# A change to a kernel

A Trainium2 kernel in Tile. Each change is traced through the code before it is run; then its result is given, and at the end why.

## The inputs

From the reference program:

~~~python
D_MODEL = 1024
BATCH = 1
SEQ = 512
DEPTH = 2
HEAD_DIM = 64
N_HEADS = D_MODEL // HEAD_DIM
BRANCH_WIDTH = N_HEADS * HEAD_DIM
N_MIXERS = 2
DILATED_PAIRS = ((128, 1), (512, 4), (2048, 16))
N_DIL_GROUPS = len(DILATED_PAIRS)
T5_BUCKETS = 32
T5_MAX_DISTANCE = 1024
GRID_W = 64
NA_ROWS = 8
NA_COLS = 16
NA_COL_BLOCK = 16
NA_SLAB = NA_COL_BLOCK + NA_COLS
RMS_EPS = 1e-6
NEG_INF = -1e30
N_A_LAYERS = (DEPTH + N_MIXERS - 1) // N_MIXERS
N_B_LAYERS = DEPTH // N_MIXERS
A_IN_COLS = N_DIL_GROUPS * 3 * BRANCH_WIDTH + BRANCH_WIDTH
B_IN_COLS = 4 * BRANCH_WIDTH
kernel_name = "hybrid_dilated_neighbourhood_encoder"
_drawn_inputs = setup_inputs
def setup_inputs(seed: int = 0) -> dict:
    key = jax.random.key(seed)
    ks = jax.random.split(key, 13)
    f32 = jnp.float32
    x = jax.random.normal(ks[0], (BATCH, SEQ, D_MODEL), f32)
    norm_gain = 1.0 + 0.02 * jax.random.normal(ks[1], (DEPTH, D_MODEL), f32)
    a_w_in = jax.random.normal(ks[2], (N_A_LAYERS, D_MODEL, A_IN_COLS), f32) * D_MODEL ** -0.5
    a_w_out = jax.random.normal(ks[3], (N_A_LAYERS, BRANCH_WIDTH, D_MODEL), f32) * BRANCH_WIDTH ** -0.5
    a_q_gain = 1.0 + 0.02 * jax.random.normal(ks[4], (N_A_LAYERS, N_DIL_GROUPS, HEAD_DIM), f32)
    a_k_gain = 1.0 + 0.02 * jax.random.normal(ks[5], (N_A_LAYERS, N_DIL_GROUPS, HEAD_DIM), f32)
    t5_bias = 0.1 * jax.random.normal(ks[6], (N_DIL_GROUPS * N_HEADS, T5_BUCKETS), f32)
    b_w_in = jax.random.normal(ks[7], (N_B_LAYERS, D_MODEL, B_IN_COLS), f32) * D_MODEL ** -0.5
    b_w_out = jax.random.normal(ks[8], (N_B_LAYERS, BRANCH_WIDTH, D_MODEL), f32) * BRANCH_WIDTH ** -0.5
    b_q_gain = 1.0 + 0.02 * jax.random.normal(ks[9], (N_B_LAYERS, HEAD_DIM), f32)
    b_k_gain = 1.0 + 0.02 * jax.random.normal(ks[10], (N_B_LAYERS, HEAD_DIM), f32)
    b_rpb = 0.1 * jax.random.normal(ks[11], (N_B_LAYERS, N_HEADS, 2 * NA_ROWS - 1, 2 * NA_COLS - 1), f32)
    return {"x": x, "norm_gain": norm_gain, "a_w_in": a_w_in, "a_w_out": a_w_out,
            "a_q_gain": a_q_gain, "a_k_gain": a_k_gain, "t5_bias": t5_bias,
            "b_w_in": b_w_in, "b_w_out": b_w_out, "b_q_gain": b_q_gain,
            "b_k_gain": b_k_gain, "b_rpb": b_rpb}
def setup_inputs(seed=0):
    import zlib
    import numpy as np
    out = dict(_drawn_inputs(seed))
    spreads = {}
    factors = {'norm_gain': 8.0,
     'a_q_gain': 8.0,
     'a_k_gain': 8.0,
     't5_bias': 8.0,
     'b_q_gain': 8.0,
     'b_k_gain': 8.0,
     'b_rpb': 7.248}
    for name, (base, spread) in spreads.items():
        noise = np.random.default_rng([zlib.crc32(name.encode()), seed]).standard_normal(out[name].shape)
        drawn = base * np.exp(spread * noise) if base else spread * noise
        out[name] = __import__('jax').numpy.asarray(drawn.astype(out[name].dtype))
    for name, factor in factors.items():
        out[name] = (out[name] * factor).astype(out[name].dtype)
    return out
~~~

## The kernel

This version passes the check below. Parts that the changes do not touch are left out, as marked.

~~~python
import math
from contextlib import ExitStack
from functools import partial
from itertools import chain, cycle, islice
import numpy as np
import concourse.bass as bass
import concourse.tile as tile
from concourse import mybir
from concourse.masks import make_identity
from concourse._compat import with_exitstack
F32 = mybir.dt.float32
F32R = mybir.dt.float32r
# ... lines 13 to 18 left out
P = 128
S = 512
D = 1024
DH = 64
NHC = 8
KT = 8
EPS = 1e-6
SCALE = DH ** -0.5
BIG = 1e30
EXT = S + 64
# ... lines 29 to 31 left out
PB = 4
# ... lines 33 to 52 left out
):
# ... lines 54 to 57 left out
    wp = ctx.enter_context(tc.tile_pool(name="wp", bufs=3))
    wk = ctx.enter_context(tc.tile_pool(name="wk", bufs=2))
    ps_acc = ctx.enter_context(tc.tile_pool(name="ps_acc", bufs=4, space=PSUM))
    ps_side = ctx.enter_context(tc.tile_pool(name="ps_side", bufs=4, space=PSUM))
    dr = ctx.enter_context(tc.tile_pool(name="dr", bufs=1, space=DRAM))
    def sb(t, off, dims):
        return bass.AP(t.tensor, t.offset + off, [t.ap[0]] + dims)
    mid_rc = lambda t: sb(t, 64, [[128, 3], [1, 8], [8, 16]])
    edge_rc = lambda t: sb(t, 0, [[448, 2], [1, 8], [8, 8]])
    mid_q = lambda t: sb(t, 0, [[128, 3], [16, 8], [1, 16]])
    edge_q = lambda t: sb(t, 384, [[64, 2], [8, 8], [1, 8]])
    mid_o = lambda t: sb(t, 64, [[128, 3], [16, 8], [1, 16]])
    edge_o = lambda t: sb(t, 0, [[448, 2], [8, 8], [1, 8]])
# ... lines 71 to 74 left out
    def bank(name):
        return ps_side.tile([P, 512], F32, tag="side", name=name)
    ident = cp.tile([P, P], F32, name="ident")
    make_identity(nc, ident)
    ones = wp.tile([P, S], F32R, tag="wh", name="ones", bufs=6)
# ... lines 80 to 87 left out
    y_d = dr.tile([P, NHC, S], F32, name="y_d")
# ... lines 89 to 99 left out
        for _ in range(3):
# ... lines 101 to 108 left out
    turn, pool = [0], [[2, 5]]
    def split(raw, n):
        h = wp.tile([P, 512], F32R, tag="wh", name="wh", bufs=6)[:, :n]
        l = wp.tile([P, 512], F32R, tag="wl", name="wl", bufs=5)[:, :n]
# ... lines 113 to 118 left out
    class Raw:
        def __init__(self, off, cols):
            self.off, self.cols, self.first, self.last, self.tile = off, cols, None, None, None
        def used(self, at):
            self.first = at if self.first is None else min(self.first, at)
            self.last = at if self.last is None else max(self.last, at)
    class Plan:
        def __init__(self):
            self.jobs, self.raws, self.sums = [], [], {}
        def raw(self, off, cols=1024):
            self.raws.append(Raw(off, cols))
            return self.raws[-1]
        def use(self, raw, n):
            step = 384 if n == 384 else 512
            for c in range(0, raw.cols, step):
                raw.used(len(self.jobs))
                self.jobs.append((raw, c, step, min(n, step)))
        def plain(self, off, n, ks):
            per = 1024 // n
            for k in range(0, ks, per):
                m = min(per, ks - k)
                self.use(self.raw(off + k * n, m * n), n)
        def sum(self, at, dst, a, b, eng):
            for raw in (dst, a, b):
                raw.used(at)
            self.sums.setdefault(at, []).append(lambda: eng.tensor_add(home(dst), a.tile, b.tile))
        def add(self, at, dst, off):
            dst.used(at)
            src = lambda: w[:, off : off + dst.cols]
            self.sums.setdefault(at, []).append(
                lambda: nc.gpsimd.dma_start(dst.tile, src(), accum_op=ALU.add)
            )
        def mixed(self, hc):
            b, j = hc * A_HC, len(self.jobs)
            b11, b21, b12, b22 = ([self.raw(b + 2048 * n + 1024 * i) for i in range(2)] for n in range(4))
# ... lines 154 to 167 stand in the diff
                due = max(0, raw.first - (0 if raw.off is None else ahead(raw)))
                if len(free) == SLOTS:
                    due = max(due, free.pop(0) + 1)
                assert due <= raw.first, (due, raw.first)
                free.append(raw.last)
                free.sort()
                at.setdefault(due, []).append(raw)
            return at
# ... lines 176 to 179 left out
    for hc in range(1, NHC):
        plan.mixed(hc)
    plan.plain((NHC - 1) * A_HC + 1024 * KT, 128, KT)
    plan.plain((NHC - 1) * A_HC + 1152 * KT, 128, KT)
    mixed_jobs = len(plan.jobs)
    def outs(b):
# ... lines 186 to 188 left out
    outs(A_OUT)
    for hc in range(NHC):
        plan.plain(B_IN + hc * B_HC, 384, KT)
        plan.plain(B_IN + hc * B_HC + 384 * KT, 128, KT)
    outs(B_OUT)
    def lead(raw):
        return 4 if raw.first < start_jobs else 12 if raw.first < mixed_jobs else 6
# ... lines 196 to 198 left out
            raw.tile = wp.tile([P, 1024], F32, tag="wraw", name="wraw", bufs=SLOTS)
        return raw.tile
    def load(raw):
# ... lines 202 to 204 left out
        dst, src = raw.tile[:, : raw.cols], w[:, raw.off : raw.off + raw.cols]
        if not begun:
            nc.sync.dma_start(dst[:, :512], src[:, :512])
            begun.append(load_x(1, 2))
            dst, src = dst[:, 512:], src[:, 512:]
# ... lines 210 to 214 left out
        for at, (raw, c, step, n) in enumerate(plan.jobs):
# ... lines 216 to 228 left out
    clock = [0.0]
    stamp = {("qk", -1): 0, ("w", -1): 0}
    stamp |= {("yb", -i, "y"): 0 for i in (1, 2, 3)}
    def matmul(o, l, r, share=1, **kw):
        cols = max(r.free_size() / 2.4, l.free_size() / 1.2)
        clock[0] += (cols if r.dtype == F32R else r.free_size() * 4 / 2.4 * l.free_size() / P) / share
        nc.tensor.matmul(o, l, r, **kw)
    def transpose(o, i):
        clock[0] += 109
        nc.tensor.transpose(o, i, ident)
# ... lines 239 to 242 left out
    def mm3_heads(os, lh, ll, rh, rl, last):
        for n, (l, r) in enumerate(((lh, rh), (lh, rl), (ll, rh))):
            for hd in range(2):
                hs = slice(64 * hd, 64 * hd + 64)
                matmul(os[hd], l(hs), r(hs), share=2, start=(n == 0), stop=(last and n == 2))
    timers = []
    def later_on(delay, job):
        timers.append((clock[0] + delay, job))
        timers.sort(key=lambda t: t[0])
# ... lines 252 to 258 left out
    def product(acc, stat, open_, evac, guard=None):
        if open_:
            acc += [ps_acc.tile([P, 512], F32, tag="acc", name="acc") for _ in range(2)]
# ... lines 262 to 273 left out
        acc = {i: ps_acc.tile([P, 512], F32, tag="acc", name="acc") for i in range(4)}
# ... lines 275 to 289 left out
    def project_t(acc):
        acc.append(ps_acc.tile([P, 512], F32, tag="acc", name="acc"))
# ... lines 292 to 295 left out
    def squares(v, ss, i, ns, on_act=True):
# ... lines 297 to 301 left out
        nc.vector.tensor_reduce(
            ss[:, i * ns : (i + 1) * ns], sq.rearrange("p (a b) -> p a b", b=64), axis=AX.X, op=ALU.add
        )
    later = []
    def head_norm(raw, ss, ns, held):
        rs = wk.tile([P, 32], F32, tag="rs", name="rs")
        rsqrt(nc.vector, rs[:, : 4 * ns], ss[:, : 4 * ns], 4 * ns, 1.0 / DH)
        def scale():
            for i in range(4):
# ... lines 311 to 313 left out
                if held:
                    tc.keep_in_program_order(m)
        if held:
            later.append(scale)
        else:
            scale()
    def transpose4(raw, c):
        tp = bank("tp")
# ... lines 322 to 335 stand in the diff
        pa = bank("pa")
        for t in range(4):
            matmul(pa[:, P * t : P * t + P], rs_n[:, t : t + 1].to_broadcast([P, P]), ident, start=True, stop=True)
# ... lines 339 to 341 left out
    pq = wk.tile([P, 4096], F32, tag="pt", name="pt", bufs=1)
    x_all = pq.rearrange("p (k t) -> p k t", k=KT)
    def load_x(k0, k1):
        nc.sync.dma_start(x_all[:, k0:k1, :], xt[:, k0:k1, :])
# ... lines 346 to 355 left out
    busy = bank("busy")
    for _ in range(9):
# ... lines 358 to 363 left out
    for i, (a, b) in enumerate(((0, 3), (1, 4), (2, 5), (6, 7))):
# ... lines 365 to 387 left out
    def mix():
        x11, x12, x21, x22 = (x_all[:, k : k + KH, t : t + H] for t in (0, H) for k in (0, KH))
        t = wk.tile([P, 2, KH, H], F32, tag="tr", name="mixed", bufs=1)
        a, b = t[:, 0], t[:, 1]
        def put(n, src, eng):
            nc.scalar.copy(mix_h[:, n], src)
            eng.tensor_sub(mix_l[:, n], src, mix_h[:, n].bitcast(F32))
# ... lines 395 to 410 left out
        oh = wk.tile([32, 896], F32, tag="k12", name="oh", bufs=1)
# ... lines 412 to 432 left out
    st = {}
    rk = wk.tile([P, 4096], F32, tag="rawk", name="rawk", bufs=1)
    def part(n, cols=512):
# ... lines 436 to 444 left out
        return wk.tile([P, 4, 512], F32, tag="rawq", name="rawq", bufs=1)
    def sums():
        return wk.tile([P, 32], F32, tag="ss", name="ss")
    def project_qk(n, ns, key, hc, guard, first=False, **kw):
        box = []
        def evac(i, acc):
            if not box:
                box.append(raw_q() if key == "rawq" else part(0) if key == "rawk" else raw_b(hc, n))
                box.append(sums())
            raw, ss = box
            dst, src = raw[:, i, :], acc[:, :n]
            if first:
                nc.scalar.copy(dst, src)
                return
            nc.scalar.activation(dst, src, AF.Copy, scale=rs_n[:, i : i + 1])
            squares(raw[:, i, : ns * 64], ss, i, ns, key != "raw")
        tile_of = lambda hn: lambda k, i: hn[:, k, P * i : P * (i + 1)]
        yield from project(tile_of(hn_h), tile_of(hn_l), n, evac, guard, **kw)
        raw, ss = box
        if first:
            st["first"] = raw, ss
            stamp["first",] = clock[0]
            return
        normed(raw, ss, ns, key, hc)
    def normed(raw, ss, ns, key, hc):
        head_norm(raw, ss, ns, key == "raw")
        st[key, hc] = raw
        stamp[key, hc] = clock[0]
    def first_out():
        raw, ss = st.pop("first")
# ... lines 475 to 478 left out
        normed(raw, ss, 8, "rawq", 0)
    def gate_a(hc):
        acc = []
# ... lines 482 to 488 stand in the diff
        acc = []
# ... lines 490 to 497 stand in the diff
        if hc == 0:
            yield from project_qk(512, 8, "rawq", hc, None, first=True, need="na")
            yield from project_qk(512, 4, "rawk", hc, ("rs", "a"), after=renorm)
            yield ("mix",)
            return
        kv, a, b, c, box = part(hc), [], [], [], [sums(), sums()]
        hn = lambda k0, t0: lambda k: (t[:, k0 + k, t0 : t0 + H] for t in (hn_h, hn_l))
        mixed = lambda n: lambda k: (t[:, n, k, :] for t in (mix_h, mix_l))
        def keep(i, acc):
            nc.scalar.copy(kv[:, 2 + i, :], acc)
        def put11(i, acc):
            nc.scalar.copy(kv[:, i, :], acc)
# ... lines 510 to 525 left out
            t = kv[:, 2 + i, :]
            nc.vector.tensor_add(t, t, acc)
            squares(t[:, :256], box[0], 2 + i, 4)
# ... lines 529 to 534 stand in the diff
        yield from product(b, mixed(1), True, put_u)
# ... lines 536 to 542 stand in the diff
            st["y_l"] = big.tile([P, KT, S], F32R, tag="yl", name="y_l")
        normed(kv, box[0], 4, "rawk", hc)
        if hc == NHC - 1:
# ... lines 546 to 552 stand in the diff
            tp = transpose4(raw, g * P)
            nc.scalar.activation(k12[:, g, :], tp, AF.Copy, scale=gk[:, g + 1 : g + 2])
# ... lines 555 to 573 stand in the diff
            yield
        stamp["q", hc] = 0
        st["q", hc] = q0h, q0l, q12, k0h, k0l
    def v_a(hc):
        yield "wait", ("vt", hc), 2500
        vt = st.pop(("vt", hc))
        tp = bank("tp")
        for i in range(4):
            transpose(tp[:, i * P : (i + 1) * P], vt[:, i * P : (i + 1) * P])
        st["v0"] = wk.tile([P, 2, 4, P], F32, tag="k12", name="v0", bufs=1)[:, 0]
        nc.scalar.copy(st["v0"], tp.rearrange("p (i c) -> p i c", i=4))
        yield
    def put_k(parts, g):
        for dh, _, src in parts:
            nc.scalar.activation(dh, src, AF.Copy, scale=gk[:, g : g + 1])
        for dh, dl, src in parts:
            nc.vector.scalar_tensor_tensor(
                dl, src, gk[:, g : g + 1], dh.bitcast(F32), op0=ALU.mult, op1=ALU.subtract
            )
    def side_by_side(o, mms, first=True):
        for i, (d, v, r) in enumerate(mms):
            for hd in range(2):
                hs = slice(64 * hd, 64 * hd + 64)
                matmul(d(o[hs]), v(hs), r(hd), start=(first and i == 0), stop=(i == len(mms) - 1))
    def gated(hc, gt, eg):
        st["gate", hc] = gt, silu(gt, eg)
        chores.append(st["gate", hc][1])
        stamp["gate", hc] = clock[0]
    def silu(gt, eg):
        for c in range(0, S, S // 2):
            g, e = gt[:, c : c + S // 2], eg[:, c : c + S // 2]
            i = nc.vector.scalar_tensor_tensor(g, e, 1.0, g, op0=ALU.add, op1=ALU.mult)
            tc.keep_in_program_order(i)
            yield
    def normalise(pr, mn):
        nc.vector.reciprocal(mn[:, 3:4], mn[:, 2:3])
        nc.scalar.activation(pr, pr, AF.Copy, scale=mn[:, 3:4])
    def put_y(hc, o, permuted, last):
        gt, rest = st.pop(("gate", hc))
        for _ in rest:
            pass
        if last and permuted:
            for c in range(4):
                q = slice(P * c, P * c + P)
                of = lambda t: t.rearrange("p (s x) -> p s x", x=16)[:, :, 4 * c : 4 * c + 4]
                nc.vector.tensor_mul(of(gt), of(gt), of(o))
                src = gt.rearrange("p (t ja x) -> p x ja t", t=4, ja=8)[:, 4 * c : 4 * c + 4]
                h, l = (t[:, hc, q].rearrange("p (x ja t) -> p x ja t", x=4, ja=8) for t in (st["y_h"], st["y_l"]))
# ... lines 622 to 650 stand in the diff
        stamp["ya", hc, "y"] = 0
    def bias_a(hc):
        e0 = wk.tile([P, 2, 256], F32, tag="e0", name="e0", bufs=1)
        e12 = wk.tile([P, 4, 224], F32, tag="e12", name="e12", bufs=1)
        for hd in range(2):
            h = 2 * hc + hd
            nc.sync.dma_start(
                e0[:, hd, :],
                bass.AP(l0_d.tensor, l0_d.offset + h * 1600 + 127, [[400, 4], [-4, 32], [1, 256]]),
            )
            for g in range(2):
                nc.sync.dma_start(
                    e12[:, 2 * hd + g, :],
                    bass.AP(l12_d.tensor, l12_d.offset + h * 512 + 256 * g + 31, [[0, 4], [-1, 32], [1, 224]]),
                )
        return e0, e12
    def bias_b(hc):
        e = wk.tile([P, 2, 384], F32, tag="k12" if hc % 2 else "e12", name="eb", bufs=1)
        for hd in range(2):
# ... lines 670 to 674 left out
            for i, st in enumerate((120, 56)):
# ... lines 676 to 680 left out
    class turner:
        def __init__(self, run):
            self.run, self.left = run, 4
            self.t = wk.tile([P, 2048], F32, tag="tr", name="tr", bufs=1)
        def put(self, src, n, off):
            dst = sb(self.t, off, [[32, n // P], [self.run, 4], [1, 32]])
            nc.vector.transpose(dst, src[:, :n].rearrange("p (i b k) -> p i b k", b=4, k=32))
        def send(self, dst, wait, pace, key=None):
            run = self.run
            d = dr.tile([4, P, run], F32, tag="td", name="td", bufs=2)
            place = dst.rearrange("p (a x) -> p a x", a=4)
            def write(b):
                tc.keep_in_program_order(nc.sync.dma_start(d[b], self.t[:, b * run : b * run + run]))
            def read(b):
                src = d[b].rearrange("(a k) x -> k a x", a=4)
                tc.keep_in_program_order(nc.sync.dma_start(place[32 * b : 32 * b + 32], src))
                self.left -= 1
                if key and not self.left:
                    stamp[key] = clock[0]
# ... lines 700 to 724 stand in the diff
                cs, n = (64, 192) if t == 0 else (0, 192) if t == 3 else (0, 256)
                tiles.append((t, [bank("log") for _ in range(2)], cs, n))
            for t, lgs, cs, n in tiles:
                ks = slice(P * t + cs, P * t + cs + n)
                qs = slice(P * t, P * t + P)
                mm3_heads(
                    [lg[:, cs : cs + n] for lg in lgs],
                    lambda hs: q0h[hs, qs], lambda hs: q0l[hs, qs],
                    lambda hs: k0h[hs, ks], lambda hs: k0l[hs, ks], False,
                )
# ... lines 735 to 747 stand in the diff
                            )
            return [
                (hd, t, *minima(hd, t, lgs[hd], cs, n)) for t, lgs, cs, n in tiles for hd in range(2)
            ]
        def minima(hd, t, lg, cs, n):
# ... lines 753 to 761 stand in the diff
                in1=e0[:, hd, cs : cs + n],
                scale=1.0,
                scalar=3.0e38,
                op0=ALU.add,
                op1=ALU.min,
                accum_out=mn[:, 0:1],
            )
            v = lambda t_: t_[:, 256:512].rearrange("p (g c) -> p g c", g=2)
            nc.vector.tensor_tensor_reduce(
                out=v(pr),
# ... lines 772 to 774 left out
                scalar=mn[:, 0:1],
                op0=ALU.add,
                op1=ALU.min,
                accum_out=mn[:, 1:2],
            )
            return pr, pr[:, cs:512], mn
# ... lines 781 to 847 stand in the diff
                    exponents(row, mn)
                    normalise(row, mn)
                yield 4000
                for hd, t, pr, _, _ in held:
                    turn_p(hd, t, pr)
                    yield
            yield from v_a(hc)
            yield "wait", ("gate", hc), 500
# ... lines 856 to 861 stand in the diff
        def pump(until=None):
            while True:
                tick()
                if until is not None and until in stamp:
                    return
                if wait[0] is not None:
                    key, delay = wait[0]
                    if key not in stamp:
                        assert until is None, (key, until)
                        return
                    due[0] = max(due[0], stamp[key] + delay)
                    wait[0] = None
                if until is None and clock[0] < due[0]:
                    return
                v = next(side, "end")
                if v == "end":
                    assert until is None or until in stamp, until
                    return
                if isinstance(v, tuple):
                    wait[0] = v[1:]
                else:
                    due[0] = clock[0] + (next(gap[0]) if v is None else v)
# ... lines 884 to 888 left out
    def out_product(key, sink):
        acc = {}
        def step(k, tiles):
            h, l = next(wsteps)
            for i, f in enumerate(tiles):
                c = slice(P * i, P * i + P)
                mm3(acc[f], h[:, c], l[:, c], st["y_h"][:, k, :], st["y_l"][:, k, :], k == 0, k == KT - 1)
                if k == KT - 1:
                    sink(f, acc[f])
                yield
        for f in range(4):
            acc[f] = ps_acc.tile([P, 512], F32, tag="acc", name="acc")
# ... lines 901 to 912 left out
        acc[7] = ps_acc.tile([P, 512], F32, tag="acc", name="acc")
# ... lines 914 to 939 left out
    def main_b(hc):
        yield from project_qk(384, 4, "raw", hc, ("qk", hc - 1) if hc else ("rs", "b"))
        acc = []
# ... lines 943 to 945 left out
        gt = wk.tile([P, S], F32, name="gt", **third)
# ... lines 947 to 953 left out
    def side_b(hc):
        if hc >= 2 and far(hc - 2):
            yield "wait", ("raw", hc), 1500
# ... lines 957 to 961 left out
        yield "wait", ("raw", hc), 12000 if hc < NHC - 1 else 11000
        raw = st.pop(("raw", hc))
        e = st.pop(("e", hc))
        qh = wk.tile([P, 512], F32R, tag="q0h", name="qh", bufs=1)
        ql = wk.tile([P, 512], F32R, tag="q0l", name="ql", bufs=1)
        kh = wk.tile([P, EXT], F32R, tag="k0h", name="kh", bufs=1)[:, :S]
        kl = wk.tile([P, EXT], F32R, tag="k0l", name="kl", bufs=1)[:, :S]
        tp = transpose4(raw, 0)
        for src, dst in ((mid_rc(tp), mid_q(qh)), (edge_rc(tp), edge_q(qh))):
            nc.scalar.copy(dst, src)
        for src, h, l in (
            (mid_rc(tp), mid_q(qh), mid_q(ql)),
            (edge_rc(tp), edge_q(qh), edge_q(ql)),
        ):
            nc.vector.tensor_sub(l, src, h.bitcast(F32))
        yield 2500 if hc < NHC - 1 else 2000
        tp = transpose4(raw, P)
# ... lines 979 to 981 left out
        pt, turners = pq[:, 2048 * (hc % 2) : 2048 * (hc % 2) + 2048], []
        at = lambda a, hd, i: 448 * a + 224 * hd + 32 * i
        def scores(u):
            lgs = [bank("log") for _ in range(2)]
            for b in (2 * u, 2 * u + 1):
                if b < 3:
                    m = lambda t_, hs: t_[hs, P * b : P * b + 256]
                else:
                    m = lambda t_, hs: sb(t_[hs], 0, [[384, 2], [1, P]])
                qs = slice(P * b, P * b + P)
                o = 256 * (b % 2)
                mm3_heads(
                    [lg[:, o : o + 256] for lg in lgs],
                    lambda hs: qh[hs, qs], lambda hs: ql[hs, qs], lambda hs: m(kh, hs), lambda hs: m(kl, hs), True,
                )
            return [(hd, u, softmax(hd, u, lgs[hd])) for hd in range(2)]
        def softmax(hd, u, lg):
            pr = wk.tile([P, 512], F32, tag="p", name="p", bufs=PB)
            for b in (2 * u, 2 * u + 1):
                mn = wk.tile([P, 4], F32, tag="mn", name="mn", bufs=4)
# ... lines 1002 to 1008 left out
                for rows, c in parts:
                    nc.vector.tensor_tensor_reduce(
# ... lines 1011 to 1015 left out
                        op0=ALU.add,
                        op1=ALU.min,
                        accum_out=mn[rows, 0:1],
                    )
                nc.scalar.activation(
                    pr[:, o : o + n], pr[:, o : o + n], AF.Exp, bias=mn[:, 0:1], scale=-1.0, accum_out=mn[:, 2:3]
                )
                normalise(pr[:, o : o + n], mn)
            return pr
        def turn_p(hd, u, pr):
            tp = bank("tp")
            n = 4 if u == 0 else 3
            for i in range(n):
                transpose(tp[:, i * P : (i + 1) * P], pr[:, i * P : (i + 1) * P])
            dst = sb(pt, at(0, hd, 4 * u), [[32, n], [448, 4], [1, 32]])
            nc.vector.tensor_copy(dst, tp[:, : n * P].rearrange("p (i a r) -> p i a r", i=n, a=4))
        def weigh():
            assert not any(t.left for t in turners)
            o = bank("o")
            mms = []
            for d, n, m, i, a in (
                (64, 128, 0, 0, 0), (0, 64, 0, 6, 0), (192, 256, 2, 3, 0), (448, 64, 3, 6, 2),
                (64, 256, 1, 1, 0), (320, 128, 3, 5, 0),
            ):
                q = [[32, min(n // 32, 4)], [1, 32]]
                p = [[448, min(n // 32, 4)], [1, 32]]
                if n == 256:
                    q, p = [[P, 2]] + q, [[32, 2]] + p
                mms.append((
                    lambda t_, d=d, q=q: sb(t_, d, q),
                    lambda hs, m=m: raw[:, m, 256 + hs.start : 256 + hs.stop],
                    lambda hd, p=p, i=i, a=a: sb(pt, at(a, hd, i), p),
                ))
            side_by_side(o, mms)
            return o
        held = []
        for u in range(2):
            held += scores(u)
            yield 1200 if u == 0 else 2400
        if far(hc):
            turned = turner(448)
            turners.append(turned)
            for hd, u, pr in held:
                turned.put(pr, 512 if u == 0 else 384, 224 * hd + 128 * u)
            later_on(9000, partial(turned.send, pt[:, :1792], 9500, 1200))
            pending.append(lambda: put_y(hc, weigh(), False, False))
            return
        for args in held:
            turn_p(*args)
            yield 1000
        if hc == NHC - 1:
            stamp["yb", "turned"] = 0
        put_y(hc, weigh(), False, hc == NHC - 1)
        yield
    def main():
        for hc in range(NHC):
            yield from main_a(hc)
        yield from out_product("ya", sink_a)
        gap[0] = cycle((500, 500, 800))
        for hc in range(2):
            st["e", hc] = bias_b(hc)
        for hc in range(NHC):
            yield from main_b(hc)
        yield from out_product("yb", sink_b)
    def side():
        for k in range(KT):
            norm(0, k, x_all[:, k, :])
            if k:
                square_a(k - 1)
# ... lines 1085 to 1091 stand in the diff
        scale_x()
        stamp["xn",] = 0
        yield 2000
        yield from mix()
        stamp["mix",] = 0
        yield "wait", ("first",), 500
# ... lines 1098 to 1100 left out
        st["e", 0] = bias_a(0)
        yield from q_a(0)
        for hc in range(NHC):
# ... lines 1104 to 1108 left out
        stamp["ya", KT - 1, "y"] = 0
        yield "wait", ("x", KT - 1), 800
# ... lines 1111 to 1114 left out
        row_scale(row_sums(st.pop("ssq")))
        stamp["rs", "b"] = 0
        yield 5000
        st["rs_half"] = wk.tile([P, 2, S], F32, tag="q12", name="rs_half", bufs=1)[:, 0]
        nc.scalar.mul(st["rs_half"], spread(), 0.5)
        stamp["rs", "all"] = 0
        for hc in range(NHC):
# ... lines 1122 to 1137 left out
    for base, n, mid, dil, step in ((0, 384, 191, 1, 1), (384, 256, 127, 4, 1), (640, 256, 127, 4, 4)):
# ... lines 1139 to 1145 left out
def _layout(x, norm_gain, a_w_in, a_w_out, a_q_gain, a_k_gain, t5_bias,
# ... lines 1147 to 1149 left out
    wa, wao = f(a_w_in)[0].reshape(KT, P, -1), f(a_w_out)[0].reshape(KT, P, D)
    wb, wbo = f(b_w_in)[0].reshape(KT, P, -1), f(b_w_out)[0].reshape(KT, P, D)
    def outs(w):
        k = KT - 1
        blk = (w[:k, :, :512], w[:k, :, 512:896], w[k:, :, :512], w[k:, :, 512:896], w[:, :, 896:])
        return [b.transpose(1, 0, 2).reshape(P, -1) for b in blk]
    def cols(w, starts):
        blk = np.concatenate([w[:, :, s : s + P] for s in starts], axis=2)
        return blk.transpose(1, 0, 2).reshape(P, -1)
    parts = []
    for hc in range(NHC):
        c = lambda g, i: (3 * g + i) * D + P * hc
        parts.append(cols(wa, [c(1, 1), c(2, 1), c(1, 2), c(2, 2)]))
        parts.append(cols(wa, [c(0, 0), c(1, 0), c(2, 0), c(0, 1)]))
        parts.append(cols(wa, [c(0, 2)]))
        parts.append(cols(wa, [9 * D + P * hc]))
    parts += outs(wao)
    for hc in range(NHC):
        parts.append(cols(wb, [i * D + P * hc for i in range(3)]))
        parts.append(cols(wb, [3 * D + P * hc]))
    parts += outs(wbo)
    w = np.concatenate(parts, axis=1)
    hg = np.concatenate([f(a_q_gain)[0], f(a_k_gain)[0], f(b_q_gain), f(b_k_gain)]).T
    hg = np.concatenate([hg, hg])
    rt = f(b_rpb)[0].transpose(0, 2, 1)
# ... lines 1175 to 1181 stand in the diff
def kernel(**inputs):
    import concourse.bacc as _bacc
    from concourse.bass_utils import run_bass_kernel_spmd as _run
    nc = _bacc.Bacc("TRN2", target_bir_lowering=False, num_devices=1)
    arrays, args = {}, []
    for name, a in zip(_NAMES, _layout(**inputs)):
        a = np.ascontiguousarray(a)
        arrays[f"in_{name}"] = a
        args.append(nc.dram_tensor(f"in_{name}", a.shape, mybir.dt.from_np(a.dtype), kind="ExternalInput").ap())
    args.append(nc.dram_tensor("out_0", (D, S), F32, kind="ExternalOutput").ap())
# ... lines 1192 to 1195 left out
    o = o.T.reshape(64, 8, D).transpose(1, 0, 2)[np.argsort(_GRID_ROWS)]
    return np.ascontiguousarray(o).reshape(1, S, D)
~~~

## The check

Each version is built for the chip and then run in the instruction-level simulator with its race detector on. The run must end, and the outputs must be finite and agree with the reference within bounds. A version can fail by a data race, a semaphore race, a deadlock, NaN or inf, wrong values, a read of memory that it has not written, or a refusal by the build. The simulator fills memory that was never written with NaN and refuses most reads of bytes that still belong to an earlier tile. Tile gives a tile its slot at its first write; tiles of one tag take their slots in the order in which the code first writes them, while other ready work may be reordered; a deadlock over slots is found when the kernel is built.

## Change 1, to the kernel above

~~~diff
--- before.py
+++ after.py
@@ -154,14 +154,16 @@
             gate = self.raw(b - A_HC + 1152 * KT)
             v = self.raw(b - A_HC + 1024 * KT)
             t2 = [self.raw(None) for _ in range(2)]
-            for part in (b11, gate, b21, b11, t2, b22, b12, v, t2):
+            late = hc == 1
+            order = (b11, gate, b21, b11, t2, b22, b12, v, t2) if late else (b11, gate, b21, v, b11, t2, b22, b12, t2)
+            for part in order:
                 for raw in part if isinstance(part, list) else [part]:
                     self.use(raw, 128 if raw in (gate, v) else 512)
             for i in range(2):
-                self.add(j + 2 + 2 * i, b11[i], b12[i].off)
-                self.sum(j + 9 + 2 * i, t2[i], b11[i], b22[i], nc.gpsimd)
+                self.add(j + (2 if late else 3) + 2 * i, b11[i], b12[i].off)
+                self.sum(j + (9 if late else 11) + 2 * i, t2[i], b11[i], b22[i], nc.vector)
                 self.add(j + 15 + 2 * i, b12[i], b22[i].off)
-                self.add(j + 17 + 2 * i, t2[i], b21[i].off)
+                self.add(j + (17 if late else 19) + 2 * i, t2[i], b21[i].off)
         def loads(self, ahead):
             at, free = {}, []
             for raw in sorted(self.raws, key=lambda r: r.first):
@@ -322,14 +324,10 @@
         for i in range(4):
             transpose(tp[:, i * P : (i + 1) * P], raw[:, i, c : c + P])
         return tp
-    def to_tjr(t):
-        return t.rearrange("p (j t r) -> p t j r", t=4, j=4)
-    def to_trj(t):
-        return t.rearrange("p (j s) -> p s j", j=4)
-    def trj(t):
-        return t.rearrange("p (s j) -> p s j", j=4)
-    def tjr(t):
+    def by_class(t):
         return t.rearrange("p (t j r) -> p t j r", t=4, j=4)
+    def by_place(t):
+        return t.rearrange("p (t r j) -> p t j r", t=4, j=4)
     ng = cp.tile([P, 2, KT], F32, name="ng")
     rs_n = cp.tile([P, 4], F32, name="rs_n")
     def spread():
@@ -482,7 +480,7 @@
         yield from project_t(acc)
         gt = wk.tile([P, S], F32, tag="gt", name="gt", bufs=2)
         eg = wk.tile([P, S], F32, tag="eg", name="eg", bufs=1)
-        nc.scalar.mul(tjr(gt), to_tjr(acc[0]), 0.5)
+        nc.scalar.mul(gt, acc[0], 0.5)
         nc.scalar.activation(eg, gt, AF.Tanh)
         gated(hc, gt, eg)
     def v0_a(hc):
@@ -490,8 +488,8 @@
         yield from project_t(acc)
         home = "q12" if hc < NHC - 1 else "tr"
         vt = wk.tile([P, 1024], F32, tag=home, name="vt", bufs=1)
-        nc.scalar.copy(trj(vt[:, 64:EXT]), to_trj(acc[0]))
-        nc.gpsimd.tensor_copy(vt[:, 0:64], vt[:, EXT - 64 : EXT])
+        nc.scalar.copy(by_place(vt[:, 64:EXT]), by_class(acc[0]))
+        nc.scalar.copy(vt[:, 0:64], vt[:, EXT - 64 : EXT])
         st["vt", hc] = vt
         stamp["vt", hc] = clock[0]
     def main_a(hc):
@@ -529,6 +527,9 @@
         yield from product(a, hn(0, 0), True, keep, ("w", hc - 2))
         yield from gate_a(hc - 1)
         yield from product(a, hn(KH, 0), False, put11)
+        if hc > 1:
+            yield "scored", hc - 1
+            yield from v0_a(hc - 1)
         yield "q", hc - 1
         box.append(raw_q())
         yield from product(c, mixed(0), True, put_v)
@@ -536,7 +537,8 @@
         yield from product(c, mixed(3), False, put12)
         yield from product(b, mixed(2), False, put22)
         normed(box[2], box[1], 8, "rawq", hc)
-        yield from v0_a(hc - 1)
+        if hc == 1:
+            yield from v0_a(hc - 1)
         yield from product(b, hn(KH, H), False, put21)
         if hc == NHC - 1:
             st["y_h"] = big.tile([P, KT, S], F32R, tag="yh", name="y_h")
@@ -546,7 +548,7 @@
             yield from v0_a(hc)
             yield from gate_a(hc)
     def k_a(hc):
-        yield "wait", ("rawk", hc), 10000
+        yield "wait", ("rawk", hc), 14000 if hc == 0 else 12500 if hc == NHC - 1 else 10000
         k12 = wk.tile([P, 2, 512], F32, tag="k12", name="k12", bufs=1)
         raw = st.pop(("rawk", hc))
         for g in range(2):
@@ -555,19 +557,21 @@
             yield
         st["k12", hc] = k12, raw[:, :, 256:]
     def q_a(hc):
-        yield "wait", ("rawq", hc), 9000
+        yield "wait", ("rawq", hc), 9000 if hc else 17000
         raw = st.pop(("rawq", hc))
         q0h = wk.tile([P, 512], F32R, tag="q0h", name="q0h", bufs=1)
         q0l = wk.tile([P, 512], F32R, tag="q0l", name="q0l", bufs=1)
         k0h = wk.tile([P, EXT], F32R, tag="k0h", name="k0h", bufs=1)
         k0l = wk.tile([P, EXT], F32R, tag="k0l", name="k0l", bufs=1)
         q12 = wk.tile([P, 2, 512], F32, tag="q12", name="q12", bufs=1)
-        tp = transpose4(raw, 3 * P)
-        put_k([(trj(k0h[:, 64:EXT]), trj(k0l[:, 64:EXT]), to_trj(tp))], 0)
+        tp = bank("tp")
+        for i in range(4):
+            transpose(tp[:, i * P : i * P + P].rearrange("p (r j) -> p j r", j=4), raw[:, i, 3 * P :])
+        put_k([(k0h[:, 64:EXT], k0l[:, 64:EXT], tp)], 0)
         yield
         tp = transpose4(raw, 0)
-        nc.scalar.copy(tjr(q0h), to_tjr(tp))
-        nc.vector.tensor_sub(tjr(q0l), to_tjr(tp), tjr(q0h.bitcast(F32)))
+        nc.scalar.copy(q0h, tp)
+        nc.vector.tensor_sub(q0l, tp, q0h.bitcast(F32))
         yield
         for g in range(2):
             nc.scalar.copy(q12[:, g, :], transpose4(raw, P + P * g))
@@ -622,29 +626,24 @@
                 nc.scalar.copy(h, src)
                 nc.vector.tensor_sub(l, src, h.bitcast(F32))
             return
-        if permuted and hc < NHC - 2:
-            nc.vector.tensor_mul(gt, gt, o)
-            send = lambda: tc.keep_in_program_order(nc.sync.dma_start(y_d[:, hc, :], gt))
-            later_on(3000, send)
-            stamp["w", hc] = 0
-            return
-        h, l, src = st["y_h"][:, hc, :], st["y_l"][:, hc, :], gt
-        if permuted:
-            nc.vector.tensor_mul(gt, gt, o)
-            src = gt.rearrange("p (t ja x) -> p x ja t", t=4, ja=8)
-            h, l = (t.rearrange("p (x ja t) -> p x ja t", t=4, ja=8) for t in (h, l))
-        else:
-            for grid, line in ((mid_rc, mid_o), (edge_rc, edge_o)):
-                nc.vector.tensor_mul(grid(gt), grid(gt), line(o))
-        nc.scalar.copy(h, src)
-        (nc.vector if last else nc.gpsimd).tensor_sub(l, src, h.bitcast(F32))
-        stamp["ya" if permuted else "yb", hc, "y"] = 0
+        h, l = st["y_h"][:, hc, :], st["y_l"][:, hc, :]
+        for grid, line in ((mid_rc, mid_o), (edge_rc, edge_o)):
+            nc.vector.tensor_mul(grid(gt), grid(gt), line(o))
+        nc.scalar.copy(h, gt)
+        (nc.vector if last else nc.gpsimd).tensor_sub(l, gt, h.bitcast(F32))
+        stamp["yb", hc, "y"] = 0
+    def weighed(hc, o):
+        gt, rest = st.pop(("gate", hc))
+        for _ in rest:
+            pass
+        nc.vector.tensor_mul(gt, gt, o)
+        return gt
     def y_back(hcs, tag):
         t = wk.tile([P, 4, S], F32, tag=tag, name="yr", bufs=1)
         nc.sync.dma_start(t[:, : len(hcs), :], y_d[:, hcs[0] : hcs[-1] + 1, :])
         return t
-    def y_split(t, j, hc):
-        src = t[:, j, :].rearrange("p (t ja x) -> p x ja t", t=4, ja=8)
+    def y_split(t, hc):
+        src = t.rearrange("p (t ja x) -> p x ja t", t=4, ja=8)
         h, l = (u[:, hc, :].rearrange("p (x ja t) -> p x ja t", x=16, ja=8) for u in (st["y_h"], st["y_l"]))
         nc.scalar.copy(h, src)
         (nc.vector if hc % 2 else nc.gpsimd).tensor_sub(l, src, h.bitcast(F32))
@@ -700,25 +699,28 @@
             for b in range(4):
                 later_on(pace * b, partial(write, b))
                 later_on(wait + pace * b, partial(read, b))
-        def move(self, dst, pace, key):
-            run = self.run
-            place = dst.rearrange("p (a x) -> p a x", a=4)
-            def step(n):
-                for b in range(4):
-                    a = (b + n) % 4
-                    src = self.t[32 * a : 32 * a + 32, b * run : b * run + run]
-                    tc.keep_in_program_order(nc.sync.dma_start(place[32 * b : 32 * b + 32, a, :], src))
-                self.left -= 1
-                if not self.left:
-                    stamp[key] = clock[0]
-            for n in range(4):
-                later_on(pace * n, partial(step, n))
     def attn_a(hc):
         e0, e12 = st.pop(("e", hc))
         q0h, q0l, q12, k0h, k0l = st.pop(("q", hc))
         k12, v12 = st.pop(("k12", hc))
-        pts, turners = [pq], []
-        at = lambda t, a, hd, i: 2048 * (t // 2) + 512 * a + 256 * hd + 128 * (t % 2) + 32 * i
+        last = hc == NHC - 1
+        t0 = pq if last else wk.tile([P, 2048], F32, tag="tr", name="pt0", bufs=1)
+        run = 1024 if last else 512
+        moved = []
+        at = lambda t, hd: 32 * (4 * hd + t)
+        def turn(hd, t, pr, n):
+            dst = sb(pq, at(t, hd) + 256 * (4 - n), [[256, n], [1024, 4], [1, 32]])
+            src = pr[:, 512 - P * n : 512]
+            nc.vector.transpose(dst, src.rearrange("p (i b k) -> p i b k", b=4, k=32))
+        def move(n):
+            place = t0.rearrange("p (a x) -> p a x", a=4)
+            for b in range(4):
+                a = (b + n) % 4
+                src = pq[32 * a : 32 * a + 32, 1024 * b : 1024 * b + 512]
+                tc.keep_in_program_order(nc.sync.dma_start(place[32 * b : 32 * b + 32, a, :], src))
+            moved.append(n)
+            if len(moved) == 4:
+                stamp["pt", hc] = clock[0]
         def scores(u):
             tiles = []
             for t in (2 * u, 2 * u + 1):
@@ -735,13 +737,13 @@
             for t, lgs, cs, n in tiles:
                 for g in range(2):
                     for j in range(4):
-                        c = P * j + 32 * t
+                        c = P * t + 32 * j
                         for hd in range(2):
                             hs = slice(64 * hd, 64 * hd + 64)
                             matmul(
                                 lgs[hd][32 * j : 32 * j + 32, 256 + P * g : 384 + P * g],
                                 q12[hs, g, c : c + 32],
-                                k12[hs, g, P * j : P * j + P],
+                                by_class(k12[hs, g, :])[:, :, j],
                                 share=2,
                                 start=False,
                                 stop=(g == 1),
@@ -753,9 +755,9 @@
             pr = wk.tile([P, 512], F32, tag="p", name="p", bufs=PB)
             mn = wk.tile([P, 4], F32, tag="mn", name="mn", bufs=4)
             if t == 0:
-                nc.gpsimd.memset(pr[:, 0:64], 0.0)
+                nc.vector.memset(pr[:, 0:64], 0.0)
             if t == 3:
-                nc.gpsimd.memset(pr[:, 192:256], BIG)
+                nc.vector.memset(pr[:, 192:256], BIG)
             nc.vector.tensor_tensor_reduce(
                 out=pr[:, cs : cs + n],
                 in0=lg[:, cs : cs + n],
@@ -781,67 +783,37 @@
         def exponents(row, mn):
             nc.scalar.activation(row, row, AF.Exp, bias=mn[:, 1:2], scale=-1.0, accum_out=mn[:, 2:3])
         def turn_p(hd, t, pr):
-            tp = bank("tp")
-            for i in range(4):
+            turn(hd, t, pr, 2)
+            tp = bank("tp")[:, :256]
+            for i in range(2):
                 transpose(tp[:, i * P : (i + 1) * P], pr[:, i * P : (i + 1) * P])
-            dst = sb(pts[0], at(t, 0, hd, 0), [[32, 4], [512, 4], [1, 32]])
-            nc.vector.tensor_copy(dst, tp.rearrange("p (i a r) -> p i a r", i=4, a=4))
+            dst = sb(pq, at(t, hd), [[256, 2], [1024, 4], [1, 32]])
+            nc.vector.tensor_copy(dst, tp.rearrange("p (i a r) -> p i a r", i=2, a=4))
         def weigh():
-            assert not any(t.left for t in turners)
             o, v0 = bank("o"), st.pop("v0")
             mms = []
             for g in range(2):
-                for j in range(4):
-                    c = P * g
-                    mms.append((
-                        lambda t_, j=j: sb(t_, 32 * j, [[256, 2], [P, 2], [1, 32]]),
-                        lambda hs, j=j, c=c: v12[:, j, c + hs.start : c + hs.stop],
-                        lambda hd, g=g, j=j: sb(pts[0], at(0, j, hd, 2 + g), [[2048, 2], [128, 2], [1, 32]]),
-                    ))
+                for b in range(4):
+                    for j in range(4):
+                        own = slice(32 * j, 32 * j + 32)
+                        c, d = P * g, 1024 * b + 256 * (2 + g)
+                        mms.append((
+                            lambda t_, j=j: sb(t_, 32 * j, [[P, 4], [1, 32]]),
+                            lambda hs, own=own, b=b, c=c: v12[own, b, c + hs.start : c + hs.stop],
+                            lambda hd, own=own, d=d: pq[own, d + at(0, hd) : d + at(0, hd) + P],
+                        ))
             for i in range(4):
-                (t0, i0), (t1, i1) = ((i - 1, 1), (i, 0)) if i else ((0, 0), (3, 1))
+                (ta, ia), (tb, ib) = ((i - 1, 1), (i, 0)) if i else ((0, 0), (3, 1))
                 mms.append((
-                    lambda t_, d=P * t0, n=P * (t1 - t0): sb(t_, d, [[n, 2], [32, 4], [1, 32]]),
+                    lambda t_, d=P * ta, n=P * (tb - ta): sb(t_, d, [[n, 2], [32, 4], [1, 32]]),
                     lambda hs, i=i: v0[:, i, hs],
-                    lambda hd, t0=t0, i0=i0, n=at(t1, 0, 0, i1) - at(t0, 0, 0, i0): sb(
-                        pts[0], at(t0, 0, hd, i0), [[n, 2], [512, 4], [1, 32]]
+                    lambda hd, ta=ta, ia=ia, n=256 * (ib - ia) + 32 * (tb - ta): sb(
+                        t0, at(ta, hd) + 256 * ia, [[n, 2], [run, 4], [1, 32]]
                     ),
                 ))
             side_by_side(o, mms)
             return o
-        if hc < NHC - 1:
-            for u in range(2):
-                turned = turner(512)
-                turners.append(turned)
-                def finish(turned, hd, t, pr, row, mn):
-                    normalise(row, mn)
-                    turned.put(pr, 512, 256 * hd + 128 * (t % 2))
-                for n, (hd, t, pr, row, mn) in enumerate(scores(u)):
-                    later_on(1300 * n, partial(exponents, row, mn))
-                    later_on(1300 * n + 1300, partial(finish, turned, hd, t, pr, row, mn))
-                key = ("pt", hc, u)
-                later_on(10000, partial(turned.move, pq[:, 2048 * u : 2048 * u + 2048], 1500, key))
-                yield 9500
-            if hc + 1 < NHC:
-                st["e", hc + 1] = bias_a(hc + 1)
-            yield from v_a(hc)
-            yield from q_a(hc + 1)
-            yield "wait", ("pt", hc, 1), 6000
-            if hc < NHC - 2:
-                put_y(hc, weigh(), True, False)
-                yield
-                return
-            back = y_back(range(4), "tr")
-            yield "wait", ("rawk", hc + 1), 0
-            put_y(hc, weigh(), True, False)
-            for n in range(4):
-                y_split(back, n, n)
-            yield "wait", ("q", hc + 1), 0
-            back = y_back(range(4, NHC - 2), "rawq")
-            yield 4000
-            for n in range(4, NHC - 2):
-                y_split(back, n - 4, n)
-        else:
+        if last:
             for u in range(2):
                 held = scores(u)
                 for _, _, _, row, mn in held:
@@ -856,6 +828,41 @@
             stamp["ya", "turned"] = 0
             put_y(hc, weigh(), True, True)
             yield
+            return
+        def finish(hd, t, pr, row, mn):
+            normalise(row, mn)
+            turn(hd, t, pr, 4)
+        for u in range(2):
+            for n, (hd, t, pr, row, mn) in enumerate(scores(u)):
+                later_on(1300 * n, partial(exponents, row, mn))
+                later_on(1300 * n + 1300, partial(finish, hd, t, pr, row, mn))
+            if u:
+                stamp["scored", hc] = 0
+                for n in range(4):
+                    later_on(8500 + 1000 * n, partial(move, n))
+            yield 9500
+        st["e", hc + 1] = bias_a(hc + 1)
+        yield from v_a(hc)
+        yield from q_a(hc + 1)
+        yield "wait", ("pt", hc), 6000
+        yield "wait", ("gate", hc), 4000
+        gt = weighed(hc, weigh())
+        if hc < NHC - 2:
+            send = lambda: tc.keep_in_program_order(nc.sync.dma_start(y_d[:, hc, :], gt))
+            later_on(3000, send)
+            stamp["w", hc] = 0
+            yield
+            return
+        back = y_back(range(4), "tr")
+        yield "wait", ("rawk", hc + 1), 0
+        y_split(gt, hc)
+        for n in range(4):
+            y_split(back[:, n, :], n)
+        yield "wait", ("q", hc + 1), 0
+        back = y_back(range(4, NHC - 2), "rawq")
+        yield 4000
+        for n in range(4, NHC - 2):
+            y_split(back[:, n - 4, :], n)
     pending = []
     def run(main, side):
         due, wait = [0.0], [None]
@@ -1085,7 +1092,7 @@
             stamp["na", k] = 0
             yield 1000
         square_a(KT - 1)
-        yield 3000
+        yield 8000
         row_scale(row_sums(st.pop("ssq")))
         yield 3000
         stamp["rs", "a"] = 0
@@ -1175,7 +1182,7 @@
     rpb = np.stack([rt[:, :, 7 - r + _GRID_ROWS] for r in _GRID_ROWS], axis=1).reshape(P, 248)
     oh, mask = _constants()
     norm_gain = norm_gain.reshape(2, KT, P).transpose(2, 0, 1)
-    xt = x[0].reshape(P, 4, KT, P).transpose(3, 2, 1, 0).reshape(P, KT, S)
+    xt = x[0].reshape(4, 32, 4, KT, P).transpose(4, 3, 0, 2, 1).reshape(P, KT, S)
     xg = x[0].reshape(8, 64, KT, P)[_GRID_ROWS].transpose(3, 2, 1, 0).reshape(P, KT, S)
     return [xt, xg, w, norm_gain, hg, t5_bias.T, rpb, oh, mask]
 _NAMES = ["xt", "xg", "w", "norm_gain", "head_gain", "t5t", "rpb", "onehot", "maskc"]
~~~

### Trace

1. The hunks in order.
 - `mixed`: job order differs for hc 1 and the rest. Sums move to `nc.vector`, and add/sum indices shift (`wraw` tiles).
 - Views `by_class`/`by_place` replace four helpers.
 - `gate_a`: plain multiply.
 - `v0_a`: new views, tail copy on ScalarE.
 - `main_a`: for hc>1, `yield "scored", hc - 1` and `v0_a` come earlier (tag `q12`).
 - `k_a`, `q_a`: delays, direct copies, a transpose with a rearranged PSUM output.
 - `put_y` is split into `put_y` and `weighed`; `y_split` takes a 2-D tile.
 - `turner.move` is removed. `attn_a` gets `t0` (tag `tr`), `turn`, `move` and new offsets in `pq`.
 - `scores`, memsets, `turn_p`, `weigh`, the tail of `attn_a`, one delay, and the `xt` layout also change.

2. Token order. Old position was 128j + p for token 4p + j. New `reshape(4,32,4,KT,P).transpose(4,3,0,2,1)` gives position 128t + 32j + r for token 128t + 4r + j. `gt` was stored as (t j r), and `acc[0]` now has that order, so the plain multiply agrees. `vt[:, 64:EXT]` as (t r j), viewed t j r, receives `by_class(acc[0])`: token order, as before. In `q_a`, row 32j + r of tile i goes to PSUM column 4r + j, so `tp` is in token order for `k0h`. The elements are 4-byte, so the 2-byte transpose pairing does not apply. `q0h` is directly (t j r). These agree.

3. Job indices. A 1024-column raw gives two jobs.
 - New order (hc ≥ 2): b11 0–3, gate 4–5, b21 6–9, v 10–11, b11 12–15, t2 16–19, b22 20–23, b12 24–27, t2 28–31.
 - `main_a` runs keep, gate, put11, v0, mixed(0), mixed(1), mixed(3), mixed(2), put21: the same order. For hc=1, v stays late in both places.
 - Adds to b11 at 3 and 5 follow its first uses (1 and 3). Sums at 11 and 13 precede t2 at 16 and 18. Adds to t2 at 19 and 21 follow 17 and 19.
 - Live raws: at 13, b11×2, t2×2, b22×2 = 6; at 17, t2×2, b22×2, b12×2 = 6. The old order also peaked at 6 (jobs 11 and 17), so `assert due <= raw.first` is no tighter.

4. Can `yield "scored", hc - 1` trip `assert until is None`? At hc=2, side must pass the end of `attn_a(0)` first. The keep product already carries guard `("w", hc - 2)`, whose stamp follows the `pt` and `gate` waits. `("rawk", 1)` is stamped at the end of `main_a(1)`. `gate_a(0)` ran in `main_a(1)`. At hc=7 the guard is `("w", 5)`, still stamped because 5 < NHC-2. `scored` is stamped after `scores(1)` is emitted, so `vt` takes the `q12` slot only after every reader of the old q12 is in the program. `v_a` then frees it before `q_a(hc)` writes the next q12. No cycle appears.

5. Can forced pumping emit u=1 before u=0's timers, with `p` at PB=4? By clock, main reaches the yield after about three products of 5.1 µs each plus side work. `scores(0)` is emitted near 12 µs and its last `finish` falls 5.2 µs later. Even if early, the exponents are other ready work. No closed wait is visible.

6. `t0` on tag `tr`: for hc<7 it is first written in `move`, last read in `weigh`. At hc=6 `back` is written after `weighed(hc, weigh())`. `move(n)` for n=0..3 copies `pq[32a.., 1024b : +512]` to `place[32b.., a, :]`: sixteen blocks, all 128×2048 elements, so nothing stays unwritten.

7. `scores`: `c = P*t + 32*j` selects queries (t, j). `by_class(k12)[:, :, j]` gives class j keys in (t r), 128 columns, as the old contiguous slice did. Output rows remain 32j + r, and the e12 pattern is unchanged. Heads use row tiles 0 and 64 (K=64), but each head has its own bank `lgs[hd]`.

8. `turn` indexing. `pr[32a+q, 128i+32b+k]` goes to `pq[32a+k, 1024b + 256i + 128hd + 32t + q]`. `weigh` reads `pq[own, 1024b + 256(2+g) + 128hd : +128]` with `v12[own, b, ...]`. For j=2, b=1, own = 64..95: keys at position 128 + 64 + r, queries of class 2 over t and q, output `[[P,4],[1,32]]` from 64. The values are right. The v0 part: at i=1, ta=0, ia=1, tb=1, ib=0, n = -256+32 = -224, so offsets run 256 then 32 (tile 1, group 0). Both lie inside `t0`. The Trainium skill does not forbid a negative step. At i=0, n=352: offsets 0 and 352 = 256+96, right.

9. Accumulation flags: the first mm per head has start, clearing the bank on that head's two quadrants. Later columns find clear bits and overwrite, then add. That agrees with the PSUM rule.

10. The geometry of these new matmuls is the next question. Formerly `v12[:, j, ...]` contracted over 128 partitions: one row tile. Now `own = slice(32*j, 32*j + 32)` gives K=32 from partition 32j, so the row tile is j. The destination is `d(o[hs])` with a single `o = bank("o")`, and j is innermost. Issue order for g=0, b=0:
 - j=0, hd0: row 0, column 0
 - j=0, hd1: row 0, column 64
 - j=1, hd0: row 32, column 0
 - j=1, hd1: row 32, column 64, and so on to j=3.
 The mms of j=0 and j=1 for hd0 write the same bank and the same quadrants 0–1, at columns 32j of each 128. The last trip (g=1, b=3, j=3) is followed by K=128 mms in the same bank.

11. Does anything order them? "PSUM — Partial Sum Buffer" in the Trainium skill says different row tiles may not access one bank at the same time, that software must synchronise them, and that such writes raise `PSUM_COLLISION` at four or more columns; here each writes 128. "TensorE: Matmul & The Clock Gate" says matmuls in different row groups run concurrently, starting about 4 ns apart. Tile gives two TensorE instructions queue order only, which does not suffice across row tiles. `side_by_side` adds no wait, and all four j share `o`. Different columns do not help, since the conflict is per bank × quadrant. Nothing closes this one.

12. Remaining places. Vector memsets replace gpsimd ones on SBUF: legal. `y_split(gt, hc)` reads the same (t ja x) layout and its end stamps `ya`. `st["y_h"]` exists before `("rawk", 7)` is stamped. For the last hc, `t0 = pq`, run=1024, and `turn_p` writes groups 0–1 by PE and 2–3 by VectorE: consistent. That path meets the same row-tile conflict.

13. Weighing: layout, slots, stamps and written bytes hold as far as printed. The one open fault is four row tiles writing bank `o` unordered in `weigh`, first met in `attn_a(0)`: a PSUM bank conflict. Whether the detector models row tiles is the uncertainty; if it does not, the values would come out right. The forecast is a data race on that bank.

Verdict before the run: it fails with a data race (chance of passing: 42 in 100).

### Result

The version deadlocked.

~~~text
DeadlockException: Deadlock detected!
Tile eb_6885 (needed by I-6886, InstDMACopy from kernel.py::670) is waiting for a slot of tag 'e12' of pool 'wk' (bufs=1); all of that tag's slots are held by e12_5788.
Tile wraw_6474 (needed by I-6475, InstDMACopy from kernel.py::212) is waiting for a slot of tag 'wraw' (without tag= or offset=, a tile's tag is its name) of pool 'wp' (bufs=8); all of that tag's slots are held by wraw_6001, wraw_6052, wraw_6070, wraw_6133, wraw_6271, wraw_6400, wraw_6418, wraw_6446.
Tile yr_6228 (needed by I-6229, InstDMACopy from kernel.py::643) is waiting for a slot of tag 'tr' of pool 'wk' (bufs=1); all of that tag's slots are held by vt_6100.
Tile wl_6274 (needed by I-6276, InstTensorTensor from kernel.py::117) is waiting for a slot of tag 'wl' (without tag= or offset=, a tile's tag is its name) of pool 'wp' (bufs=5); all of that tag's slots are held by wl_6055, wl_6073, wl_6105, wl_6136, wl_6255.
Tile wh_6306 (needed by I-6308, InstTensorCopy from kernel.py::113) is waiting for a slot of tag 'wh' (without tag= or offset=, a tile's tag is its name) of pool 'wp' (bufs=6); all of that tag's slots are held by wh_6054, wh_6072, wh_6104, wh_6135, wh_6254, wh_6273.
If the tiles on a line above must be live at the same time, raise bufs= for their tag or give some of them another tag.
  line 1199, in kernel: with tile.TileContext(nc, schedule_with_timeline_sim=True) as tc:
~~~

## Trying a fix

The message's `yr_6228` is `back = y_back(range(4), "tr")` in `attn_a(6)`; tag `tr` (bufs=1) is held by `vt_6100`, the tile of `v0_a(7)`, whose home is `tr` at the last hc. The change moved this `y_back` behind the gate wait and `weighed(hc, weigh())`, since `t0` now needs `tr` until then, so `vt` got in first. `vt` is last read in `v_a(7)`, after the scores and turns of `attn_a(7)`. Those never finish: `e12_5788` is still held. They follow the `y_split` calls of `back`; what ties them to these is not shown. The `wh`, `wl` and `wraw` lines are likely `out_product` waiting for the same y values. A repair must give `back` a slot that no later reader holds. `rawq` is free once `q_a(7)` has read it, and already takes the second `back`; `tr` stays for `t0`, then `vt`.

~~~diff
--- before.py
+++ after.py
@@ -854,5 +854,5 @@
             yield
             return
-        back = y_back(range(4), "tr")
+        back = y_back(range(4), "rawq")
         yield "wait", ("rawk", hc + 1), 0
         y_split(gt, hc)
~~~

The first `back` then waits only for the readers of raw q in `q_a(7)`, which stand earlier, and the second `back` only for the first four splits. `vt` waits for `weigh` of hc 6 alone. Both tiles have 2048 columns, the size `rawq` already holds, so space does not grow. Risks are a left-out use of `rawq`, a cycle whose unprinted link lies elsewhere, and a race or wrong value in `weigh` that the deadlock hid. Chance of passing: 72 in 100.

The patched version failed with a data race.

~~~text
PsumBankConflict: PSUM bank conflict (core 0): PE WRITE(o_1416) and the earlier PE WRITE(o_1416) both use PSUM bank 7, partitions 0-31, and nothing orders them: the earlier instruction is PE instruction #579 and engine PE is only synchronized with PE instructions through #545. PSUM collision: two Tensor Engine matmuls from different row tiles (stationary operands at SBUF partitions 0 and 32, tiling mode 32x64) write the same PSUM bank quadrant (partitions 0-63 and 0-63) without ordering. The PE array runs different row tiles of one tiling mode concurrently; on trn2 this is NRT error 1004 (PSUM_COLLISION) at 4 or more fp32 columns per matmul and silently wrong sums at 1-2 columns. Order the two with a semaphore wait, or put them on different banks. (neuron-cc's scheduler fences such pairs, in a pass concourse does not run; Tile serializes the accesses to each PSUM bank.)
[cut]
~~~

### A second try, on top of the first

The run shows the deadlock gone and a second fault, which it hid, in view; the message is cut after its first entry. Steps 10 and 11 found it. In `weigh`, `own = slice(32 * j, 32 * j + 32)` makes j the row tile of a K=32 matmul, and all four j write the one bank `o_1416`: stationary operands at partitions 0 and 32, both outputs on partitions 0-63 of bank 7. Queue order is all that PE has between them: the earlier write is #579, and PE is synchronized only through #545. Disjoint columns do not help. A repair needs one bank per row tile. Class j fills only columns 32j of each 128, so four `o` tiles can hold whole results if the v0 products are cut by class too; the gate product then reads class j from its own tile. Both readers need that, `weighed` and the last `put_y`. `weigh` of `side_b` keeps K=128 and one row tile.

~~~diff
--- before.py
+++ after.py
@@ -618,8 +618,9 @@
             pass
         if last and permuted:
+            for j in range(4):
+                own = by_class(gt)[:, :, j]
+                nc.vector.tensor_mul(own, own, by_class(o[j])[:, :, j])
             for c in range(4):
                 q = slice(P * c, P * c + P)
-                of = lambda t: t.rearrange("p (s x) -> p s x", x=16)[:, :, 4 * c : 4 * c + 4]
-                nc.vector.tensor_mul(of(gt), of(gt), of(o))
                 src = gt.rearrange("p (t ja x) -> p x ja t", t=4, ja=8)[:, 4 * c : 4 * c + 4]
                 h, l = (t[:, hc, q].rearrange("p (x ja t) -> p x ja t", x=4, ja=8) for t in (st["y_h"], st["y_l"]))
@@ -637,5 +638,7 @@
         for _ in rest:
             pass
-        nc.vector.tensor_mul(gt, gt, o)
+        for j in range(4):
+            own = by_class(gt)[:, :, j]
+            nc.vector.tensor_mul(own, own, by_class(o[j])[:, :, j])
         return gt
     def y_back(hcs, tag):
@@ -791,10 +794,10 @@
             nc.vector.tensor_copy(dst, tp.rearrange("p (i a r) -> p i a r", i=2, a=4))
         def weigh():
-            o, v0 = bank("o"), st.pop("v0")
-            mms = []
-            for g in range(2):
-                for b in range(4):
-                    for j in range(4):
-                        own = slice(32 * j, 32 * j + 32)
+            weights, v0 = [], st.pop("v0")
+            for j in range(4):
+                o, mms = bank("o"), []
+                own = slice(32 * j, 32 * j + 32)
+                for g in range(2):
+                    for b in range(4):
                         c, d = P * g, 1024 * b + 256 * (2 + g)
                         mms.append((
@@ -803,15 +806,16 @@
                             lambda hd, own=own, d=d: pq[own, d + at(0, hd) : d + at(0, hd) + P],
                         ))
-            for i in range(4):
-                (ta, ia), (tb, ib) = ((i - 1, 1), (i, 0)) if i else ((0, 0), (3, 1))
-                mms.append((
-                    lambda t_, d=P * ta, n=P * (tb - ta): sb(t_, d, [[n, 2], [32, 4], [1, 32]]),
-                    lambda hs, i=i: v0[:, i, hs],
-                    lambda hd, ta=ta, ia=ia, n=256 * (ib - ia) + 32 * (tb - ta): sb(
-                        t0, at(ta, hd) + 256 * ia, [[n, 2], [run, 4], [1, 32]]
-                    ),
-                ))
-            side_by_side(o, mms)
-            return o
+                for i in range(4):
+                    (ta, ia), (tb, ib) = ((i - 1, 1), (i, 0)) if i else ((0, 0), (3, 1))
+                    mms.append((
+                        lambda t_, d=P * ta + 32 * j, n=P * (tb - ta): sb(t_, d, [[n, 2], [1, 32]]),
+                        lambda hs, i=i: v0[:, i, hs],
+                        lambda hd, ta=ta, d=256 * ia + run * j, n=256 * (ib - ia) + 32 * (tb - ta): sb(
+                            t0, at(ta, hd) + d, [[n, 2], [1, 32]]
+                        ),
+                    ))
+                side_by_side(o, mms)
+                weights.append(o)
+            return weights
         if last:
             for u in range(2):
~~~

Each bank now sees one K=32 row tile, then K=128 products, which are another tiling mode; the message speaks of row tiles of one mode. The first matmul of each head starts its own bank, and only written columns are read. The four `o` tiles fill all four `side` slots, which is safe if every earlier bank is last used before `weigh`, as all printed ones are. Risks are a check across modes and a fault still hidden. Chance of passing: 70 in 100.

The patched version passed the check.

The pass confirms that `weigh` was the remaining fault for the check; the patched version was not run on a chip. Both patches cure. Given up are the interleaving of classes, free `side` slots during `weigh` and the per-chunk gate product. Try 1 guessed at left-out lines; its "waits only for the readers of raw q" omits the writes of `y_d`. "starts its own bank" is wrong: both heads share each `o`, in separate quadrants. Two sentences are too strict. Try 1's "must give `back` a slot that no later reader holds" leaves out a stamp that makes `v0_a(7)` wait until `back` is written. Try 2's "needs one bank per row tile" leaves out a wait between the writes, which the message offers too.

## Why change 1 failed

Tiles of one tag are first written in the order in which the code writes them, so a single slot goes to them in that order. With `back` and `vt` both on `tr`, `back` had to be written first, since `vt` is freed only in `v_a(7)`. No stamp made `main_a(7)` wait for that; before the change only pacing likely kept it so.

The likely trigger is pacing on both sides. Besides the later `back`, for hc>1 the diff takes `v0_a(hc - 1)` out from between the `rawq` stamp and `put21`. That brings the `vt` write at the end of `v0_a(7)` about 24 × 213 ns ≈ 5.1 µs nearer the stamp, to roughly 10.2 µs after it instead of 15.4.

What holds `v_a(7)` behind `back` is not shown. Another tag for `back` removes the need for that order, and the next run met no deadlock.

The second fault follows the skill's PSUM rule: writes from different row tiles of one tiling mode that would meet in one bank and 32-partition quadrant need separate banks, a wait or an explicit drain. The former `v12[:, j, ...]` contracted over all 128 partitions, one row tile.

On a chip. The build stops while the instructions are being ordered, so no program exists and nothing reaches a chip.

The trace in hindsight. Step 6 closed `tr` with "`back` is written after `weighed(hc, weigh())`", as if `t0` were its only other user. Step 1 gave the moved `v0_a` the tag `q12`, which is true of those calls, but left out the unmoved `v0_a(7)`, whose `vt` is on `tr`. The line `home = "q12" if hc < NHC - 1 else "tr"` is printed in the diff and adds a third tile, written by `main`, while `back` is written by `side`. Step 4 examined the moved `v0_a` only for `q12`, and step 13's claim that the slots hold inherits the gap, so its "one open fault" is false: there were two.

Steps 10 and 11 named a different fault, row tiles sharing bank `o`. The build stopped before it could be run. Once the deadlock was gone the run reported it, which also settles step 13's doubt: the detector does model row tiles. The patched version gives each class its own bank and passes.

To carry over. When a change moves work between two interleaved emitters, list every tile of each tag whose slots can all be held at once (with bufs=1, one tile is enough), conditional tags at the last iteration included, and find the stamp that fixes their first-write order. If only delays order them, recount the delays after the move, or give one tile a tag that no later reader holds. A fault found elsewhere does not end the search: the build may stop at another one first.
